# A change to a kernel

A Trainium2 kernel in Tile. Each change is traced through the code before it is run; then its result is given, and at the end why.

## The inputs

From the reference program:

~~~python
D_MODEL = 1024
BATCH = 1
SEQ = 256
DEPTH = 1
DEC_BATCH = 1
DEC_SEQ = 32
PAST_LEN = 256
CHUNK = 64
A_HEADS = 4
A_HEAD_DIM = 256
A_WIDTH = A_HEADS * A_HEAD_DIM
B_HEADS = 8
B_HEAD_DIM = 128
B_WIDTH = B_HEADS * B_HEAD_DIM
IDX_HEADS = 8
IDX_DIM = 64
TOPK_MAX = 256
Q_BLOCK = 16
N_BUCKETS = 32
MAX_DISTANCE = 128
LN_EPS = 1e-5
HEAD_NORM_EPS = 1e-6
DN_ALPHA = (2 * DEPTH) ** 0.25
DN_BETA = (8 * DEPTH) ** -0.25
COL_SIZES = (A_WIDTH, A_WIDTH, A_WIDTH, A_WIDTH, A_WIDTH, A_HEADS, A_HEADS,
             B_WIDTH, B_WIDTH, B_WIDTH, B_WIDTH, IDX_HEADS * IDX_DIM, IDX_DIM, IDX_HEADS,
             D_MODEL, D_MODEL)
IN_COLS = sum(COL_SIZES)
kernel_name = 'hybrid_mlstm_dsa_stream_step'
_drawn_inputs = setup_inputs
def setup_inputs(seed: int = 0) -> dict:
    key = jax.random.key(seed)
    ks = jax.random.split(key, 20)
    nrm = lambda i, shape: jax.random.normal(ks[i], shape, jnp.float32)
    return {
        'x_prompt': nrm(0, (BATCH, SEQ, D_MODEL)),
        'x_sample': nrm(1, (DEC_BATCH, DEC_SEQ, D_MODEL)),
        'cache_k': nrm(2, (DEC_BATCH, PAST_LEN, B_HEADS, B_HEAD_DIM)),
        'cache_v': nrm(3, (DEC_BATCH, PAST_LEN, B_HEADS, B_HEAD_DIM)),
        'cache_idx_k': nrm(4, (DEC_BATCH, PAST_LEN, IDX_DIM)),
        'state_C': nrm(5, (DEC_BATCH, A_HEADS, A_HEAD_DIM, A_HEAD_DIM)) * 0.1,
        'state_n': nrm(6, (DEC_BATCH, A_HEADS, A_HEAD_DIM)) * 0.5,
        'state_m': nrm(7, (DEC_BATCH, A_HEADS)),
        'w_in': nrm(8, (D_MODEL, IN_COLS)) * (D_MODEL ** -0.5),
        'b_gates': jnp.concatenate([0.1 * nrm(9, (A_HEADS,)),
                                    jnp.linspace(3.0, 6.0, A_HEADS, dtype=jnp.float32) + 0.01 * nrm(10, (A_HEADS,))]),
        'a_norm_g': 1.0 + 0.01 * nrm(11, (A_WIDTH,)),
        'w_out_a': nrm(12, (A_WIDTH, D_MODEL)) * (A_WIDTH ** -0.5) * DN_BETA,
        'w_out_b': nrm(13, (B_WIDTH, D_MODEL)) * (B_WIDTH ** -0.5) * DN_BETA,
        'w_o': nrm(14, (D_MODEL, D_MODEL)) * (D_MODEL ** -0.5) * DN_BETA,
        'rel_bias': 0.2 * nrm(15, (N_BUCKETS, B_HEADS)),
        'ln_g': 1.0 + 0.01 * nrm(16, (D_MODEL,)),
        'ln_b': 0.01 * nrm(17, (D_MODEL,)),
    }
def setup_inputs(seed=0):
    import zlib
    import numpy as np
    out = dict(_drawn_inputs(seed))
    spreads = {}
    factors = {'cache_k': 4.35,
     'cache_v': 3.473,
     'cache_idx_k': 3.929,
     'a_norm_g': 8.0,
     'w_out_b': 2.891,
     'rel_bias': 8.0,
     'ln_g': 5.714,
     'ln_b': 5.743}
    for name, (base, spread) in spreads.items():
        noise = np.random.default_rng([zlib.crc32(name.encode()), seed]).standard_normal(out[name].shape)
        drawn = base * np.exp(spread * noise) if base else spread * noise
        out[name] = __import__('jax').numpy.asarray(drawn.astype(out[name].dtype))
    for name, factor in factors.items():
        out[name] = (out[name] * factor).astype(out[name].dtype)
    return out
~~~

## The kernel

This version passes the check below. Parts that the changes do not touch are left out, as marked.

~~~python
from collections import defaultdict
from contextlib import ExitStack
import numpy as np
import concourse.bass as bass
import concourse.tile as tile
from concourse import mybir
from concourse._compat import with_exitstack
F32 = mybir.dt.float32
F32R = mybir.dt.float32r
BF = mybir.dt.bfloat16
AF = mybir.ActivationFunctionType
OP = mybir.AluOpType
AX = mybir.AxisListType
PSUM = bass.MemoryType.PSUM
DRAM = bass.MemoryType.DRAM
D = 1024
TP = 256
TS = 32
T = TP + TS
KT = D // 128
AH, AD = 4, 256
BH, BD = 8, 128
IH, ID = 8, 64
CHUNK = 64
WARM = 18
MID = 4
FIRST = 5
LEAD = T + 128 * FIRST
CALM = 8
PAST = 256
ALPHA = 2.0 ** 0.25
LN_EPS = 1e-5
HEAD_EPS = 1e-6
NREL = 416
REL0 = 287
RUNS = (8, 12, 16, 23, 32, 46, 64, 91)
MASK = -1e30
NOT_ADMISSIBLE = -3.0e38
TAKEN = -3.39e38
TAKEN_LIMIT = -3.2e38
SIZES = [("qa", 1024), ("ka", 1024), ("va", 1024), ("oa", 1024), ("za", 1024), ("ia", 4), ("fa", 4),
         ("qb", 1024), ("kb", 1024), ("vb", 1024), ("zb", 1024), ("qi", 512), ("ki", 64), ("wi", 8),
         ("ga", 1024), ("gb", 1024)]
START = {}
_o = 0
for _n, _s in SIZES:
    START[_n] = _o
    _o += _s
def tile_order():
    order = [("sm", 0)] + [("qi", j) for j in range(4)]
    for h in range(BH):
        order += [("qb", h), ("kb", h)]
    order += [("vb", k) for k in range(KT)]
    for h in range(AH):
        for n in ("qa", "ka"):
            order += [(n, 2 * h), (n, 2 * h + 1)]
    order += [("va", k) for k in range(KT)]
    order += [("zb", j) for j in range(8)]
    for h in range(AH):
        for j in (2 * h, 2 * h + 1):
            order += [("oa", j), ("za", j)]
    for j in range(8):
        order += [("gb", j), ("wb", j)]
    for j in range(8):
        order += [("ga", j), ("wa", j)]
    order += [("wo", k) for k in range(KT)]
    return order
ORDER = tile_order()
NT = len(ORDER)
POS = {t: i for i, t in enumerate(ORDER)}
def ap_of(t, offset, dims):
    return bass.AP(tensor=t.tensor, offset=t.offset + offset, ap=dims)
@with_exitstack
def body(ctx, tc, a, o):
    nc = tc.nc
    pe, act, dve, pool, sp = nc.tensor, nc.scalar, nc.vector, nc.gpsimd, nc.sync
    P = ctx.enter_context(tc.tile_pool(name="keep", bufs=1))
    ps = ctx.enter_context(tc.tile_pool(name="ps", bufs=1, space=PSUM))
    dr = ctx.enter_context(tc.tile_pool(name="dr", bufs=1, space=DRAM))
    ctx.enter_context(tc.manual_schedule())
    def sb(name, shape, dt=F32, tag=None, bufs=1):
        return P.tile(shape, dt, name=name, tag=tag or name, bufs=bufs)
    def bank(name, n=512):
        return ps.tile([128, 512], F32, name=name, tag="side", bufs=6)
    jobs = defaultdict(list)
    procs = []
    def at(slot, fn, *args):
        jobs[slot].append((fn, args))
    def start(slot, gen):
        at(slot, procs.append, gen)
    quads = tuple(slice(32 * i, 32 * i + 32) for i in range(4))
    def carry(out, turned, rows):
        for i in rows:
            for k in range(4):
                pool.tensor_copy(out(quads[k], quads[i]), turned(quads[i], quads[k]))
    store, lazy = {}, {}
    stage = {}
    split = {}
    high = set()
    loaded = set()
    def load_tile(t):
        if t >= NT or t in loaded:
            return
        loaded.add(t)
        stage[t] = sb(f"wst{t}", [128, KT * 128], tag="wst", bufs=8)
        sp.dma_start(stage[t], a["w"][:, t - FIRST])
    def pair(name):
        return (sb(f"wh{name}", [128, KT * 128], F32R, tag="wh", bufs=4),
                sb(f"wl{name}", [128, KT * 128], F32R, tag="wl", bufs=4))
    def split_hi(t):
        if t >= NT or t in high:
            return
        load_tile(t)
        split[t] = pair(t)
        act.copy(split[t][0], stage[t])
        high.add(t)
    def split_lo(t):
        if t >= NT:
            return
        wh, wl = split[t]
        dve.tensor_tensor(wl, stage[t], wh.bitcast(F32), OP.subtract)
    xh = sb("xh", [128, KT, T], F32R)
    xl = sb("xl", [128, KT, T], F32R)
    warm = sb("warm", [128, 256], BF)
    dve.memset(warm, 0.0)
    wp = bank("warm_p")
    def keep_warm(n):
        for _ in range(n):
            pe.matmul(wp[:, :256], lhsT=warm[:, :128], rhs=warm, start=True, stop=True)
    keep_warm(WARM)
    early = sb("early", [128, 2064], tag="v1l")
    bms = early[:, 512:1088].rearrange("p (g t) -> p g t", g=2)
    kiT = early[:, 1088:1376]
    cki = early[:, 1376:1632]
    early2 = sb("early2", [8, NREL + 40], tag="vaT")
    rtab, rbt = early2[:, 0:NREL], early2[:, NREL:]
    lead = [sb(f"wst_k{k}", [128, KT * 128], tag="wst", bufs=8) for k in range(KT)]
    cut = T + 128
    sp.dma_start(lead[0][:, 0:cut], a["first"][:, 0, 0:cut])
    act.dma_start(lead[0][:, cut:LEAD], a["first"][:, 0, cut:])
    for k in range(1, KT):
        sp.dma_start(lead[k][:, 0:LEAD], a["first"][:, k])
    leads = []
    for k in range(KT):
        raw, (wh, wl) = lead[k], pair(f"_k{k}")
        leads.append((wh, wl))
        act.copy(xh[:, k], raw[:, 0:T])
        if k == 0:
# ... lines 149 to 167 left out
    ang = sb("ang", [128, 8])
    at(40, lambda: sp.dma_start(ang, a["a_norm_g"]))
    def bias_table():
        r = rtab
        row = dr.tile([8, 384], F32, name="rrow")
        rows = dr.tile([8, 320], F32, name="rrows")
        scr = dr.tile([128, 8, 384], F32, name="rscr")
        scs = dr.tile([TS, 8, 320], F32, name="rscs")
        pool.tensor_copy(r[:, REL0 - 7:REL0 + 1], rbt[:, 32:40])
        pool.tensor_copy(r[:, REL0 + 1:REL0 + 8], rbt[:, 17:24])
        for i, n in enumerate(RUNS):
            end = RUNS[i + 1] if i < 7 else 288
            pool.tensor_copy(r[:, REL0 - end + 1:REL0 - n + 1], rbt[:, 8 + i:9 + i].to_broadcast([8, end - n]))
            end = min(end, 129)
            pool.tensor_copy(r[:, REL0 + n:REL0 + end], rbt[:, 24 + i:25 + i].to_broadcast([8, end - n]))
            if i == 3:
                yield
# ... lines 185 to 196 left out
        bm = sb("bm", [128, 8, 384], tag="a5")
        store["bm"] = bm
        sp.dma_start(bm[:, :, 0:256], ap_of(scr, 127, [[8 * 384 - 1, 128], [384, 8], [1, 256]]))
        yield
        for i in range(4):
            sp.dma_start(bms[32 * i:32 * i + 32],
                         ap_of(scs, i * 320 + 31, [[8 * 320 - 1, TS], [4 * 320, 2], [1, T]]))
        yield
# ... lines 205 to 216 left out
    def evac_small(p):
        sm = early[:, 1632:1920]
        store["sm"] = sm
        act.copy(sm, p[:, :T])
        at(cur[0] + 1, small_parts)
    def small_parts():
        sm = store["sm"]
        act.copy(kiT[0:64], sm[0:64])
        dve.tensor_copy(kiT[64:128], sm[0:64])
# ... lines 226 to 228 left out
        ig, z = gt[:, 0], gt[:, 1]
        store["gt"] = gt
        store["ig"], store["z"] = ig, z
        act.activation(ig, sm[64:68], AF.Identity, bias=small[:, 0:1])
        dve.tensor_scalar(z, sm[96:100], small[:, 1:2], None, op0=OP.add)
        start(cur[0] + 1, gates())
        procs.append(index_weights())
        at(cur[0] + 3, lambda: sp.dma_start(o["idx_k"], kiT[0:64]))
    def index_weights():
        rows = dr.tile([8, T], F32, name="rwi")
        sp.dma_start(rows, store["sm"][68:76])
        yield
        sp.dma_start(wn, ap_of(rows, 128, [[1, 128], [T, 8], [1, 1]]))
# ... lines 242 to 251 left out
    def gates():
        ig, z = store["ig"], store["z"]
        t = [store["gt"][:, 2 + i] for i in range(4)]
        ones = store["gt"][:, 6]
        dve.memset(store["gt"][:, 5:7], 1.0)
        dve.scalar_tensor_tensor(t[0], z, -1.0, z, op0=OP.mult, op1=OP.max)
        yield
        act.activation(t[1], t[0], AF.Exp, scale=-1.0)
        yield
        dve.tensor_scalar(t[0], t[1], 2.0, None, op0=OP.add)
        yield
        dve.reciprocal(t[0], t[0])
# ... lines 264 to 266 left out
        dve.tensor_mul(t[1], t[0], t[0])
        dve.tensor_scalar(t[2], t[1], 1.0 / 17.0, None, op0=OP.mult)
        for k in range(7, 0, -1):
            dve.scalar_tensor_tensor(t[2], t[2], 1.0 / (2 * k + 1), t[1], op0=OP.add, op1=OP.mult)
            if k % 3 == 0:
                yield
        dve.scalar_tensor_tensor(t[2], t[2], 1.0, t[0], op0=OP.add, op1=OP.mult)
        yield
        dve.tensor_scalar(t[0], z, 0.0, None, op0=OP.min)
        lf = t[1]
        dve.scalar_tensor_tensor(lf, t[2], -2.0, t[0], op0=OP.mult, op1=OP.add)
        yield
        b, m = t[0], t[2]
        dve.tensor_tensor_scan(b[:, :TP], ones[:, :TP], lf[:, :TP], 0.0, op0=OP.mult, op1=OP.add)
        dve.tensor_tensor_scan(b[:, TP:], ones[:, TP:], lf[:, TP:], 0.0, op0=OP.mult, op1=OP.add)
        yield
        dve.tensor_tensor_scan(m[:, :TP], lf[:, :TP], ig[:, :TP], 0.0, op0=OP.add, op1=OP.max)
        dve.tensor_tensor_scan(m[:, TP:], lf[:, TP:], ig[:, TP:], small[:, 2:3], op0=OP.add, op1=OP.max)
        yield
        gt = store["gt"]
        g, emn, wst, u, tail = (gt[:, i] for i in (0, 1, 2, 3, 5))
        ums, dec = tail[:, 0:TS], tail[:, TS:TS + 1]
        dve.tensor_sub(g, ig, b)
        dve.tensor_sub(u, b, m)
        dve.tensor_scalar(ums, u[:, TP:], small[:, 2:3], None, op0=OP.add)
        m_out = sb("m_out", [4, 2])
        dve.tensor_copy(m_out[:, 0:1], m[:, TP - 1:TP])
        dve.tensor_copy(m_out[:, 1:2], m[:, T - 1:T])
        at(cur[0] + 3, lambda: sp.dma_start(o["m"], m_out))
        yield
        act.activation(emn, m, AF.Exp, scale=-1.0)
# ... lines 298 to 302 left out
        rows = dr.tile([6, 4, T], F32, name="rgate")
# ... lines 304 to 320 left out
        act.activation(qscale, qscale, AF.Exp)
        dve.tensor_tensor(wms, wms, smask, OP.add)
        act.activation(wms, wms, AF.Exp, bias=gns[:, 0:1])
        for h in range(AH):
# ... lines 325 to 334 left out
    def evac_qi(j, p):
        act.copy(qis[:, j], p[:, TP:T])
        half = (slice(0, 64), slice(64, 128))
        parts = [(e, slice(t0, t1), slice(c, c + t1 - t0))
                 for e, t0, t1, c in ((0, 64, 128, 128), (0, 128, 256, 0), (1, 64, 256, 192))]
        for e, new, c in parts:
            act.copy(qst[half[e], j, c], p[half[e], new])
        for e, new, c in parts:
            own, other = half[e], half[1 - e]
            dve.tensor_tensor(qst[other, j, c], p[own, new], qst[own, j, c].bitcast(F32), OP.subtract)
    def index():
# ... lines 346 to 348 left out
        for j in range(IH // 2):
            p = [bank(f"ix{j}{e}") for e in range(2)]
            both = p[1][:, 256:384]
            for k in (kih, kil):
                pe.matmul(both, lhsT=qst[:, j, 128:256], rhs=k[:, 0:128],
                          start=(k is kih), stop=(k is kil))
            for e in range(2):
                for k in (kih, kil):
                    pe.matmul(p[e][:, 0:256], lhsT=qst[:, j, 256 * e:256 * e + 128], rhs=k, start=(k is kih), stop=(k is kil))
            for e in range(2):
                h = 2 * j + e
                n = 256 + 128 * e
                r = sb(f"r{h}", [128, 384], tag="lg", bufs=3)
                act.activation(r[:, :n], p[e][:, :n], AF.Relu)
                for c, w in ((slice(0, 256), wn[:, h:h + 1]), (slice(256, 384), wp0[:, j:j + 1]))[:1 + e]:
                    if j == 0 and (e == 0 or c.start):
                        dve.tensor_scalar(acc[:, c], r[:, c], w, None, op0=OP.mult)
                    else:
                        dve.scalar_tensor_tensor(acc[:, c], r[:, c], w, acc[:, c], op0=OP.mult, op1=OP.add)
            yield
            if j == 1:
                q = [bank(f"ixs{par}") for par in range(2)]
                for part in range(2):
                    for par in range(2):
                        r = slice(64 * par, 64 * par + 64)
                        c, keys = ((slice(0, 256), cki[r]), (slice(256, T), kiT[r, TP:T]))[part]
                        for i in range(4):
                            pe.matmul(q[par][32 * i:32 * i + 32, c], lhsT=qis[r, i], rhs=keys, start=True, stop=True)
                for par in range(2):
                    dve.tensor_scalar(srel[par], q[par][:, :T], 0.0, ws[:, par:par + 1], op0=OP.max, op1=OP.mult)
                dve.tensor_tensor(srel[0], srel[0], srel[1], OP.add)
            if j == 2:
                act.copy(accs[0:64], srel[0][64:128])
                pool.tensor_tensor(accs[0:64], accs[0:64], srel[0][0:64], OP.add)
            if j == 3:
                act.copy(srel[1][0:32], accs[32:64])
                pool.tensor_tensor(accs[0:32], accs[0:32], srel[1][0:32], OP.add)
            yield
        for i in range(1, 4):
            act.copy(accs[32 * i:32 * i + 32], accs[0:32])
        odd = sb("odd", [128, 384], tag="lg", bufs=3)
        dve.tensor_copy(odd[64:128, 0:128], acc[0:64, 256:384])
        dve.tensor_tensor(acc[64:128, 256:384], acc[64:128, 256:384], odd[64:128, 0:128], OP.add)
        dve.memset(acc[0:64, 192:256], NOT_ADMISSIBLE)
        top = sb("top", [128, 3, 8])
        for r in range(9):
            if r % 2:
                yield
            for i, (w, rows) in enumerate(((acc[:, 256:384], 128), (acc[:, 0:256], 128), (accs, 128))):
                if r == 8 and i < 2:
                    continue
                tt = top[:rows, i]
                dve.max(tt, w)
                dve.match_replace(w, tt, w, TAKEN)
            yield
        bm = store["bm"]
        dve.memset(acc[0:64, 256:256 + 64], TAKEN)
        dve.memset(acc[0:64, 256 + 64:384], NOT_ADMISSIBLE)
        mk = sb("mk", [128, 384], tag="lg", bufs=3)
        mks = srel[0]
        dve.tensor_scalar(mk, acc, TAKEN_LIMIT, MASK, op0=OP.is_gt, op1=OP.mult)
        dve.tensor_scalar(mks, accs, TAKEN_LIMIT, MASK, op0=OP.is_gt, op1=OP.mult)
        yield
        for h in range(0, 8, 2):
            dve.tensor_tensor(bm[:, h:h + 2], bm[:, h:h + 2], mk[:, None, :].to_broadcast([128, 2, 384]), OP.add)
            if h % 4 == 0:
                yield
        dve.tensor_tensor(bms, bms, mks[:, None, :].to_broadcast([128, 2, T]), OP.add)
        store["masked"] = True
    qbT = sb("qbT", [128, 8, T], tag="a1")
    kbT = sb("kbT", [128, 8, T], tag="a2")
    vn = sb("vn", [128, 2, D], tag="a6")
    vs = sb("vs", [128, 2, 128], tag="v1s")
    xs0 = sb("xs0", [128, KT, TS])
    at(10, lambda: sp.dma_start(xs0, a["first"][:, :, TP:T]))
    cv = sb("cv", [128, 2, D], tag="cv")
    obT = qbT
    def load_cache_k():
        lazy["ckT"] = sb("ckT", [128, 8, PAST], tag="a4")
        sp.dma_start(lazy["ckT"], a["cache_k"])
    at(18, load_cache_k)
    at(22, lambda: sp.dma_start(cv, a["cache_v"]))
    scale = float(np.float32(BD ** -0.5))
    def two_parts(name, src, hi_tag, lo_tag, bufs=1):
        hi, lo = (sb(f"{name}{n}", list(src.shape), F32R, tag=t, bufs=bufs) for n, t in (("h", hi_tag), ("l", lo_tag)))
        act.copy(hi, src)
        dve.tensor_tensor(lo, src, hi.bitcast(F32), OP.subtract)
        return hi, lo
    def three(out, lh, ll, rh, rl, first=True, last=True):
        pe.matmul(out, lhsT=lh, rhs=rh, start=first, stop=False)
        pe.matmul(out, lhsT=lh, rhs=rl, start=False, stop=False)
        pe.matmul(out, lhsT=ll, rhs=rh, start=False, stop=last)
    def sample_logits():
        two = range(2)
        lazy["as"] = q = [bank(f"as{g}") for g in two]
        for c, keys in ((slice(0, 256), lazy["ckT"]), (slice(256, T), kbT[:, :, TP:T])):
            for g in two:
                for i in range(4):
                    h = 4 * g + i
                    pe.matmul(q[g][32 * i:32 * i + 32, c], lhsT=qbT[:, h, TP:T], rhs=keys[:, h], start=True, stop=True)
    def attn_sample():
        while "masked" not in store:
            yield
        two = range(2)
        q = lazy["as"]
        lgs = [sb(f"lgs{g}", [128, 384], tag="lg", bufs=3)[:, :T] for g in two]
        sts = [sb(f"sts{g}", [128, 4], tag="st", bufs=3) for g in two]
        for g in two:
            dve.scalar_tensor_tensor(lgs[g], q[g][:, :T], scale, bms[:, g], op0=OP.mult, op1=OP.add)
            dve.tensor_reduce(sts[g][:, 0:1], lgs[g], axis=AX.X, op=OP.max, negate=True)
        yield
        for lg, st in zip(lgs, sts):
            act.activation(lg, lg, AF.Exp, bias=st[:, 0:1], accum_out=st[:, 2:3])
        yield
        for g in two:
            lg, st = lgs[g], sts[g]
            dve.reciprocal(st[:, 1:2], st[:, 2:3])
            dve.tensor_scalar(lg, lg, st[:, 1:2], None, op0=OP.mult)
            dve.transpose(bms[:, g], lg)
        pts = [sb(f"pst{g}", [128, 384], tag="kw", bufs=2) for g in two]
        for g in two:
            dve.memset(pts[g][:, 256:384], 0.0)
        for g in two:
            pt = pts[g][:, 0:256].rearrange("p (b k) -> p b k", b=2)
            turned = bms[:, g, 0:256].rearrange("p (b k) -> p b k", b=2)
            carry(lambda p, c: pt[p, :, c], lambda p, c: turned[p, :, c], range(4))
            for i in range(4):
                pool.tensor_copy(pts[g][quads[i], 256 + 32 * i:288 + 32 * i], bms[quads[i], g, 256:T])
        yield
        yield
        yield
        yield
        yield
        q = [bank(f"os{g}") for g in two]
        for g in two:
            for b in range(3):
                for i in range(4):
                    c = slice(128 * (4 * g + i), 128 * (4 * g + i) + 128)
                    pe.matmul(q[g][32 * i:32 * i + 32, 0:128],
                              lhsT=pts[g][:, 128 * b + 32 * i:128 * b + 32 * i + 32],
                              rhs=cv[:, b, c] if b < 2 else vs[:, g], start=(b == 0), stop=(b == 2))
        on = [sb(f"on{g}", [128, 128], tag="ba", bufs=2) for g in two]
        for g in two:
            act.copy(on[g], q[g][:, 0:128])
        yield
        p = bank("ost")
        for g in two:
            pe.transpose(p[:, 128 * g:128 * g + 128], on[g], ident)
        act.copy(obT[:, :, TP:T], p[:, 0:256].rearrange("p (h t) -> p h t", h=8))
    def attn(h):
        while "masked" not in store:
            yield
        bm = store["bm"]
        qh, ql = two_parts(f"q{h}", qbT[:, h, 128:256], "qph", "qpl")
        kh, kl = two_parts(f"k{h}", kbT[:, h, 0:256], "kph", "kpl")
        yield
        q = bank(f"al{h}")
        pe.matmul(q[:, 256:384], lhsT=qbT[:, h, 0:128], rhs=kbT[:, h, 0:128], start=True, stop=True)
        three(q[:, 0:256], qh, ql, kh, kl)
        lg = sb(f"lg{h}", [128, 384], tag="lg", bufs=3)
        st = sb(f"st{h}", [128, 8], tag="st", bufs=3)
        dve.scalar_tensor_tensor(lg, q[:, :384], scale, bm[:, h], op0=OP.mult, op1=OP.add)
        parts = (slice(0, 256), slice(256, 384))
        for i, s in enumerate(parts):
            dve.tensor_reduce(st[:, i:i + 1], lg[:, s], axis=AX.X, op=OP.max, negate=True)
        yield
        for i, s in enumerate(parts):
            act.activation(lg[:, s], lg[:, s], AF.Exp, bias=st[:, i:i + 1], accum_out=st[:, 4 + i:5 + i])
        yield
        dve.reciprocal(st[:, 2:4], st[:, 4:6])
        turned = bm[:, h].rearrange("p (c k) -> p c k", c=3)
        for i, s, c in ((0, parts[0], slice(128, 384)), (1, parts[1], slice(0, 128))):
            dve.tensor_scalar(lg[:, s], lg[:, s], st[:, 2 + i:3 + i], None, op0=OP.mult)
            dve.transpose(bm[:, h, c], lg[:, s])
        ptf = sb(f"pt{h}", [128, 384], tag="kw", bufs=2)
        pt3 = ptf.rearrange("p (c k) -> p c k", c=3)
        carry(lambda p, c: pt3[p, :, c], lambda p, c: turned[p, :, c], range(4))
        yield
        yield
        yield
        vh, vl = two_parts(f"v{h}", vn[:, 0, 128 * h:128 * h + 128], "vph", "vpl")
        pt = ptf[:, 256:384]
        ph, pl = (sb(f"pt{n}{h}", [128, 256], F32R, tag="hn", bufs=2) for n in "hl")
        act.copy(ph, ptf[:, 0:256])
        dve.tensor_tensor(pl, ptf[:, 0:256], ph.bitcast(F32), OP.subtract)
        yield
        c = slice(128 * h, 128 * h + 128)
        q = bank(f"av{h}")
        three(q[:, 0:256], vh, vl, ph, pl, last=False)
        pe.matmul(q[:, 128:256], lhsT=vn[:, 1, c], rhs=pt, start=False, stop=True)
        act.copy(obT[:, h, 0:TP], q[:, 0:TP])
    qaT = sb("qaT", [128, 8, T], tag="a3")
    kaT = sb("kaT", [128, 8, T])
    def load_states():
        lazy["stC"] = sb("stC", [128, 4, 2, 257])
        sp.dma_start(lazy["stC"], a["state_C"])
    def load_state():
        lazy["v1h"] = sb("v1h", [128, AH, 2, 258], F32R, tag="cv")
        lazy["v1l"] = sb("v1l", [128, AH, 2, 258], F32R, tag="v1l")
        pool.memset(lazy["v1h"][:, :, :, 256:258].bitcast(F32), 1.0)
        pool.memset(lazy["v1l"][:, :, :, 256:258].bitcast(F32), 0.0)
    at(POS["zb", 7], load_state)
    at(POS["qa", 6], load_states)
    def mlstm(h):
        d = slice(2 * h, 2 * h + 2)
# ... lines 554 to 557 left out
        GT = lazy["GT"]
# ... lines 559 to 592 left out
        for _ in range(4):
            yield
        while "state_done" not in store or cur[0] <= POS["za", 2 * h + 1] + 1:
            yield
        bah, bal = branch_a()
        ba = []
        for vb in range(2):
            ba.append(sb(f"ba{h}{vb}", [128, TP], tag="ba", bufs=2))
            dve.tensor_tensor(ba[vb], hn[:, vb], GT[:, 2 * h + vb, :TP], OP.mult)
        yield
        for vb in range(2):
            j = 2 * h + vb
            act.copy(bah[:, j, :TP], ba[vb])
            dve.tensor_tensor(bal[:, j, :TP], ba[vb], bah[:, j, :TP].bitcast(F32), OP.subtract)
    def k_natural():
        for h in range(AH):
            k = kaT[:, 2 * h:2 * h + 2, 0:TP]
            turned = sb(f"kn{h}", [128, 2, TP], tag="kw", bufs=2)
            for i in range(2):
                dve.transpose(turned[:, i], k[:, i])
            turned = turned.rearrange("p d (b k) -> p b d k", b=2)
            kn = k.rearrange("p b (d k) -> p b d k", d=2)
            for i in range(4):
                carry(lambda p, c: kn[p, :, :, c], lambda p, c: turned[p, :, :, c], (i,))
                yield
    def k_weighted(h):
        if h == 0:
            lazy["kwh"] = sb("kwh", [128, AH, 2, 256], F32R, tag="a1")
            lazy["kwl"] = sb("kwl", [128, AH, 2, 256], F32R, tag="a3")
        kwh, kwl = lazy["kwh"][:, h], lazy["kwl"][:, h]
        for b in range(2):
            k = kaT[:, 2 * h + b, 0:TP]
            act.activation(kwh[:, b], k, AF.Identity, scale=gnat[:, b, 2, h:h + 1])
            dve.scalar_tensor_tensor(kwl[:, b], k, gnat[:, b, 2, h:h + 1], kwh[:, b].bitcast(F32),
                                     op0=OP.mult, op1=OP.subtract)
    def state_prompt(h):
        kwh, kwl, v1h, v1l = (lazy[n][:, h] for n in ("kwh", "kwl", "v1h", "v1l"))
        if h == 0:
            lazy["oc"] = sb("oc_all", [128, AH, 2, 257], tag="a6")
        oc = lazy["oc"][:, h]
        for kd in range(2):
            p = ps.tile([128, 512], F32, name=f"c{h}{kd}", tag="proj", bufs=2)
            k = slice(128 * kd, 128 * kd + 128)
            for b in range(2):
                pe.matmul(p[:, :258], lhsT=kwh[:, b, k], rhs=v1h[:, b], start=(b == 0), stop=False)
                pe.matmul(p[:, :258], lhsT=kwh[:, b, k], rhs=v1l[:, b], start=False, stop=False)
                pe.matmul(p[:, :258], lhsT=kwl[:, b, k], rhs=v1h[:, b], start=False, stop=(b == 1))
            act.copy(oc[:, kd], p[:, :257])
            if h == AH - 1:
                act.dma_start(o["C_prompt"][:, h, kd:kd + 1], oc[:, kd:kd + 1])
        if h < AH - 1:
            act.dma_start(o["C_prompt"][:, h], oc)
    def branch_a():
        if "bah" not in lazy:
            lazy["bah"] = sb("bah", [128, 8, T], F32R, tag="a1")
            lazy["bal"] = sb("bal", [128, 8, T], F32R, tag="a6")
        return lazy["bah"], lazy["bal"]
    def head_norm(h, num, emn, **kw):
# ... lines 651 to 662 left out
        dve.tensor_mul(d0, d1, d1)
        dve.scalar_tensor_tensor(d0, d0, HEAD_EPS, ag[:, :, 1], op0=OP.mult, op1=OP.add)
        pool.tensor_tensor(d1, d0, mhalf[:, :n], OP.pow)
        yield
# ... lines 667 to 670 left out
    def sample_scores():
        lazy["ss"] = s = bank("ss")
        for h in range(AH):
            for kd in range(2):
                pe.matmul(s[32 * h:32 * h + 32, 0:TS], lhsT=kaT[:, 2 * h + kd, TP:T], rhs=qaT[:, 2 * h + kd, TP:T],
                          start=(kd == 0), stop=(kd == 1))
    def mlstm_sample():
# ... lines 678 to 685 left out
        for h in range(AH):
            dve.tensor_tensor(qs[:, 2 * h:2 * h + 2], q3[:, 2 * h:2 * h + 2],
                              qscale[:, h:h + 1, :].to_broadcast([128, 2, TS]), OP.mult)
        yield
        yield
# ... lines 691 to 700 left out
        num = bank("ns")
        pe.matmul(num[:, :257], lhsT=sw, rhs=v1[:, :257], start=True, stop=False)
        for kd in range(2):
            for h in range(AH):
# ... lines 705 to 707 left out
        kw = sb("kws", [128, 256], tag="sw", bufs=2)
        dve.tensor_scalar(kw, kn.rearrange("p d k -> p (d k)"), gns[:, 2:3], None, op0=OP.mult)
        yield
        for kd in range(2):
            p = [bank(f"cs{h}{kd}") for h in range(AH)]
            for h in range(AH):
                pe.matmul(p[h][:, :257], lhsT=kw[quads[h], 128 * kd:128 * kd + 128], rhs=v1[quads[h], :257],
                          start=True, stop=True)
            for h in range(AH):
                dve.scalar_tensor_tensor(stC[:, h, kd], stC[:, h, kd], decb[:, h:h + 1], p[h][:, :257],
                                         op0=OP.mult, op1=OP.add)
            yield
        store["state_done"] = True
        at(cur[0] + 2, lambda: sp.dma_start(o["C_sample"], stC))
        while cur[0] <= POS["za", 7] + 6:
            yield
        turned = qs.rearrange("p (d h) t -> p d (h t)", d=2)
        hT = hn[:, 0].rearrange("p (d k) -> p d k", d=2)
        for vb in range(2):
            dve.transpose(turned[:, vb], hT[:, vb])
        carry(lambda p, c: hT[p, :, c], lambda p, c: turned[p, :, c], range(4))
        for _ in range(4):
            yield
        GT = lazy["GT"]
        bah, bal = branch_a()
        ba = sb("bas", [128, 2, 4, TS], tag="ba", bufs=2)
        for vb in range(2):
            dve.tensor_tensor(ba[:, vb], hT[:, vb].rearrange("p (h t) -> p h t", h=4),
                              GT[:, vb:8:2, TP:T], OP.mult)
        yield
        for vb in range(2):
            act.copy(bah[:, vb:8:2, TP:T], ba[:, vb])
            dve.tensor_tensor(bal[:, vb:8:2, TP:T], ba[:, vb], bah[:, vb:8:2, TP:T].bitcast(F32), OP.subtract)
    mhalf = sb("mhalf", [128, 3])
    at(20, lambda: dve.memset(mhalf, -0.5))
    tmp_sig = {}
    def halves(hi, lo, j, v):
        act.copy(lazy[hi][:, j], v)
        dve.tensor_tensor(lazy[lo][:, j], v, lazy[hi][:, j].bitcast(F32), OP.subtract)
    def natural_copies(dst, p):
        for i in (2, 0, 1, 3):
            act.copy(dst[:, i // 2, 512 * (i % 2):512 * (i % 2) + 512], p[i])
    def evac(t, p):
        n, j = ORDER[t]
        if p is None:
            return
        q = None if n == "va" else p[:, :T]
        if n == "sm":
            evac_small(p)
        elif n == "qi":
            evac_qi(j, p)
        elif n == "qb":
            act.copy(qbT[:, j], q)
        elif n == "kb":
            act.copy(kbT[:, j], q)
            if j == BH - 1:
                at(t + 3, lambda: sp.dma_start(o["k"], kbT))
        elif n == "vb":
            act.copy(kaT[:, j], q)
            dve.transpose(qaT[:, j], kaT[:, j])
# ... lines 768 to 772 left out
            if j == KT - 1:
                for i in range(4):
                    for k in range(4):
                        pool.tensor_copy(vs[quads[i], :, quads[k]], qaT[quads[k], i:8:4, TP:T])
                at(t + 9, lambda: sp.dma_start(o["v"][0:TP].rearrange("(b p) c -> p b c", p=128), vn[:, 0:2]))
                for g in range(2):
                    at(t + 9, lambda g=g: sp.dma_start(
                        ap_of(o["v"], TP * D + 512 * g, [[128, 4], [D, TS], [1, 128]]), vs[:, g]))
        elif n == "qa":
# ... lines 782 to 790 left out
        elif n == "zb":
# ... lines 792 to 797 left out
            dve.tensor_tensor(sg, sg, obT[:, j], OP.mult)
            at(t + 2, halves, "bbh", "bbl", j, sg)
        elif n == "oa":
            if j == 0:
# ... lines 802 to 806 left out
            dve.scalar_tensor_tensor(sg, q, ang[:, j:j + 1], sg, op0=OP.mult, op1=OP.mult)
            dve.tensor_tensor(lazy["GT"][:, j], lazy["GT"][:, j], sg, OP.mult)
        elif n in ("gb", "ga"):
            sg = sb(f"sg{t}", [128, T], tag="sg", bufs=3)
            act.activation(sg, q, AF.Sigmoid)
            tmp_sig[n, j] = sg
        elif n == "wb":
            if j == 0:
                lazy["mB"] = sb("mB", [128, 8, T], tag="a3")
            dve.tensor_tensor(lazy["mB"][:, j], q, tmp_sig["gb", j], OP.mult)
        elif n == "wa":
            if j == 0:
                lazy["mxh"] = sb("mxh", [128, 8, T], F32R, tag="a4")
                lazy["mxl"] = sb("mxl", [128, 8, T], F32R, tag="a2")
                lazy["mxs"] = sb("mxs", [128, 8, TS])
            sg = tmp_sig["ga", j]
            dve.tensor_tensor(sg, q, sg, OP.mult)
            dve.tensor_tensor(sg, sg, lazy["mB"][:, j], OP.add)
            pool.tensor_copy(lazy["mxs"][:, j], sg[:, TP:T])
            halves("mxh", "mxl", j, sg)
    def moving(n):
        if n == "wb":
            return lazy["bbh"], lazy["bbl"]
        if n == "wa":
            return lazy["bah"], lazy["bal"]
        return xh, xl
    def product(t, side):
        n, j = ORDER[t]
        if n == "wo":
            natural(t, 0)
            side()
            natural(t, 1)
            return None
        if n == "va":
            return values(t, n, j, side)
        h, l = moving(n)
        wh, wl = split.pop(t)
        p = out_bank(t)
        for k in range(KT):
            if k == MID:
                side()
            c = slice(128 * k, 128 * k + 128)
            pe.matmul(p[:, :T], lhsT=wh[:, c], rhs=h[:, k], start=(k == 0), stop=False)
            pe.matmul(p[:, :T], lhsT=wh[:, c], rhs=l[:, k], start=False, stop=False)
            pe.matmul(p[:, :T], lhsT=wl[:, c], rhs=h[:, k], start=False, stop=(k == KT - 1))
        if (n, j) == ("vb", KT - 1):
            sample_logits()
        return p
    def values(t, n, k, side):
        if k == 0:
            b = [bank(f"{n}p{i}") for i in range(3)]
            lazy["vp"] = b[:2] + [out_bank(t) for _ in range(2)] + b[2:]
        banks = lazy["vp"]
        wh, wl = split.pop(t)
        for i in range(4):
            if i == 2:
                side()
            r = slice(128 * (i // 2), 128 * (i // 2) + 128)
            c = slice(512 * (i % 2), 512 * (i % 2) + 512)
            pe.matmul(banks[i], lhsT=xh[:, k, r], rhs=wh[:, c], start=(k == 0), stop=False)
            pe.matmul(banks[i], lhsT=xh[:, k, r], rhs=wl[:, c], start=False, stop=False)
            pe.matmul(banks[i], lhsT=xl[:, k, r], rhs=wh[:, c], start=False, stop=(k == KT - 1))
        if k % 4 == 3:
            for kk in range(k - 3, k + 1):
                w = stage[t - k + kk].rearrange("p (i c) -> p i c", i=4)
                for i in range(4):
                    pe.matmul(banks[4][32 * i:32 * i + 32, 0:256], lhsT=xs0[:, kk], rhs=w[:, i],
                              start=(kk == 0), stop=(kk == KT - 1))
        if k < KT - 1:
            return None
        sample_scores()
        return banks
    def natural(t, rows, columns=(0, 1)):
        k = t - POS["wo", 0]
        if k == 0:
            lazy["yp", rows] = [bank(f"yn{rows}{c}") for c in range(2 if rows < 2 else 1)]
        wh, wl = split[t]
        h, l = lazy["mxh"], lazy["mxl"]
        first, last = k == 0, k == KT - 1
        three_ = ((h, wh), (h, wl), (l, wh))
        if rows < 2:
            r = slice(128 * rows, 128 * rows + 128)
            for c in columns:
                p = lazy["yp", rows][c]
                c = slice(512 * c, 512 * c + 512)
                for i, (x, w) in enumerate(three_):
                    pe.matmul(p, lhsT=x[:, k, r], rhs=w[:, c], start=first and i == 0, stop=last and i == 2)
            return
        p, = lazy["yp", rows]
        for q in range(4):
            pe.matmul(p[32 * q:32 * q + 32, 0:256], lhsT=lazy["mxs"][:, k], rhs=stage[t][:, 256 * q:256 * q + 256],
                      start=first, stop=last)
    def out_bank(t):
        if t < FIRST:
            return bank(f"pj{t}")
        return ps.tile([128, 512], F32, name=f"pj{t}", tag="proj", bufs=2)
    def first_products():
        p = [out_bank(t) for t in range(FIRST)]
        for k, (wh, wl) in enumerate(leads):
            for tiles in ((0,), (1, 2, 3, 4)) if k == 0 else (range(FIRST),):
                for w, x in ((wh, xh), (wh, xl), (wl, xh)):
                    for t in tiles:
                        new = slice(CHUNK if ORDER[t][0] == "qi" else 0, T)
                        pe.matmul(p[t][:, new], lhsT=w[:, 128 * t:128 * t + 128], rhs=x[:, k, new],
                                  start=(k == 0 and w is wh and x is xh), stop=(k == KT - 1 and w is wl))
        return p
    def load_tail():
        lazy["xn"] = sb("xn", [128, 2, D], tag="vaT")
        sq = sb("sq", [128, 4, 256], tag="stC")
        lazy["zs"], lazy["gs"], lazy["bs"], lazy["xs"] = (sq[:, i] for i in range(4))
        lazy["bst"] = sb("bst", [128, 2, 2, 6], tag="sg", bufs=3)
        lazy["bss"] = sb("bss", [128, 4, 6])
        sp.dma_start(lazy["xn"], a["x_nat"][0:TP].rearrange("(b p) c -> p b c", p=128))
        sp.dma_start(lazy["xs"], ap_of(a["x_nat"], TP * D, [[256, 4], [D, TS], [1, 256]]))
    def load_affine():
        lazy["z"] = sb("z_", [128, 2, D], tag="xl")
        gb = sb("lngb", [128, 2, D], tag="xh")
        lazy["g"], lazy["b"] = gb[:, 0], gb[:, 1]
        for n, src in (("g", "ln_g"), ("b", "ln_b")):
            sp.dma_start(lazy[n], ap_of(a[src], 0, [[0, 128], [1, D]]))
            for q in range(4):
                sp.dma_start(lazy[n + "s"][32 * q:32 * q + 32], ap_of(a[src], 256 * q, [[0, 32], [1, 256]]))
    at(POS["ga", 3], load_tail)
    at(POS["wo", 0], load_affine)
    def statistics(b, r, records):
        mv = sb(f"mv{b}", [128, 2])
        nr = sb(f"nr{b}", [128, 2])
        dve.bn_aggr(mv[r], records)
        dve.tensor_scalar(mv[r, 1:2], mv[r, 1:2], LN_EPS, None, op0=OP.add)
        pool.tensor_tensor(nr[r, 1:2], mv[r, 1:2], mhalf[r, 0:1], OP.pow)
        return mv, nr
    def finish():
        z, zs, bst, bss = lazy["z"], lazy["zs"], lazy["bst"], lazy["bss"]
        g, be = lazy["g"], lazy["b"]
        def residual(b, c):
            half = slice(512 * c, 512 * c + 512)
            dve.scalar_tensor_tensor(z[:, b, half], lazy["xn"][:, b, half], ALPHA, lazy["yp", b][c],
                                     op0=OP.mult, op1=OP.add)
            dve.bn_stats(bst[:, b, c], z[:, b, half])
        def centred(b):
            mv, nr = statistics(b, slice(0, 128), bst[:, b].rearrange("p a b -> p (a b)"))
            dve.scalar_tensor_tensor(z[:, b], z[:, b], mv[:, 0:1], g, op0=OP.subtract, op1=OP.mult)
            return nr[:, 1:2]
        def scaled(b, rs):
            for c in (slice(0, 512), slice(512, 1024)):
                dve.scalar_tensor_tensor(z[:, b, c], z[:, b, c], rs, be[:, c], op0=OP.mult, op1=OP.add)
        def put(b, c):
            c = slice(512 * c, 512 * c + 512)
            sp.dma_start(o["y"][128 * b:128 * b + 128, c], z[:, b, c])
        late = range(NT - 4, NT)
        for rows in (0, 2, 1):
            for c in range(2 if rows < 2 else 1):
                for t in late if rows < 2 else range(POS["wo", 0], NT):
                    natural(t, rows, (c,))
        for c in range(2):
            residual(0, c)
        rs = centred(0)
        p, = lazy["yp", 2]
        r = slice(96, 128)
        dve.scalar_tensor_tensor(zs, lazy["xs"], ALPHA, p[:, 0:256], op0=OP.mult, op1=OP.add)
        dve.bn_stats(bss[:, 3], zs)
        for q in range(3):
            dve.tensor_copy(bss[r, q], bss[32 * q:32 * q + 32, 3])
        mv, nr = statistics(2, r, bss[r].rearrange("p a b -> p (a b)"))
        for q in range(4):
            pool.tensor_copy(nr[32 * q:32 * q + 32, 0:1], mv[r, 0:1])
        for q in range(3):
            pool.tensor_copy(nr[32 * q:32 * q + 32, 1:2], nr[r, 1:2])
        scaled(0, rs)
        for c in range(2):
            put(0, c)
        residual(1, 0)
        dve.scalar_tensor_tensor(zs, zs, nr[:, 0:1], lazy["gs"], op0=OP.subtract, op1=OP.mult)
        dve.scalar_tensor_tensor(zs, zs, nr[:, 1:2], lazy["bs"], op0=OP.mult, op1=OP.add)
        sp.dma_start(ap_of(o["y"], TP * D, [[256, 4], [D, TS], [1, 256]]), zs)
        residual(1, 1)
        rs = centred(1)
        state_prompt(1)
        scaled(1, rs)
        for c in range(2):
            put(1, c)
        for h in range(2, AH):
            state_prompt(h)
    start(FIRST + 3, index())
    s0 = POS["vb", 7] + 4
    start(s0 - 2, attn_sample())
    for h in range(BH):
        start(s0 + 2 + (5 * h) // 2, attn(h))
    for h in range(AH):
        start(POS["za", 2 * h + 1] - 4, mlstm(h))
    start(POS["zb", 0], mlstm_sample())
    start(POS["gb", 6], k_natural())
    for h in range(AH):
        at(POS["wo", 0] + h, k_weighted, h)
    at(POS["wo", 0] + 3, state_prompt, 0)
    cur = [0]
    def side():
        for fn, args in jobs.pop(cur[0], []):
            fn(*args)
        for g in list(procs):
            if next(g, StopIteration) is StopIteration:
                procs.remove(g)
    def free_from(i):
        n, j = ORDER[i - 8]
        return POS[n, j | 3] if n == "va" else 0
    first = first_products()
    for t in (FIRST, FIRST + 1):
        split_hi(t)
        split_lo(t)
    split_hi(FIRST + 2)
    held = {FIRST: (0, 1), FIRST + 1: (2,), FIRST + 2: (3,), FIRST + 3: (4,)}
    for t in range(FIRST, NT - 4):
        cur[0] = t
        for i in range(FIRST, t + 10):
            if free_from(i) <= t:
                load_tile(i)
        if FIRST < t < CALM:
            evac(t - 1, prev)
        for i in held.get(t, ()):
            evac(i, first[i])
        if t < CALM:
            split_hi(t + 3)
        split_lo(t + 2)
        if t >= CALM:
            evac(t - 1, prev)
            split_hi(t + 3)
        prev = product(t, side)
    split_lo(NT - 2)
    split_hi(NT - 1)
    split_lo(NT - 1)
    finish()
    assert not procs and not jobs, (procs, jobs)
def constants():
    cst = np.zeros((128, 160), np.float32)
    i = np.arange(128)
    cst[i, i] = 1.0
    s, l = np.meshgrid(i, i, indexing="ij")
    cst[:, 128:160] = np.tile(np.where(s > l, MASK, 0.0)[:TS, :TS], (4, 1))
    return cst
def pack_weights(x, w_in, w_out_a, w_out_b, w_o):
# ... lines 1047 to 1049 left out
    for t, (n, j) in enumerate(ORDER):
        if n == "sm":
            cols = ((0, "ki", 64), (64, "ia", 4), (68, "wi", 8), (96, "fa", 4))
            for at, src, size in cols:
                w[:, t, :, at:at + size] = (w_in[:, START[src]:START[src] + size]
                                            .reshape(KT, 128, size).transpose(1, 0, 2))
            continue
# ... lines 1057 to 1069 left out
def kernel(x_prompt, x_sample, cache_k, cache_v, cache_idx_k, state_C, state_n, state_m,
# ... lines 1071 to 1077 left out
    rb = f(rel_bias).T
    st = np.concatenate([f(state_C)[0], f(state_n)[0][:, :, None]], axis=2)
    first, w = pack_weights(x, f(w_in), f(w_out_a), f(w_out_b), f(w_o))
    ins = {
# ... lines 1082 to 1099 left out
    for name, v in ins.items():
        arrays["in_" + name] = v
        a[name] = nc.dram_tensor("in_" + name, v.shape, mybir.dt.from_np(v.dtype), kind="ExternalInput").ap()
    for name, shape in outs.items():
        o[name] = nc.dram_tensor("out_" + name, shape, F32, kind="ExternalOutput").ap()
# ... lines 1105 to 1109 left out
    k = r["k"].transpose(2, 1, 0)
    v = r["v"].reshape(T, BH, BD)
    ki = r["idx_k"].T
    cp = r["C_prompt"].transpose(1, 2, 0, 3).reshape(4, 256, 257)
    cs = r["C_sample"].transpose(1, 2, 0, 3).reshape(4, 256, 257)
    m = r["m"]
    return tuple(c(t[None]) for t in (
        y[:TP], y[TP:], k[:TP], v[:TP], ki[:TP], cp[:, :, :256], cp[:, :, 256], m[:, 0],
        k[TP:], v[TP:], ki[TP:], cs[:, :, :256], cs[:, :, 256], m[:, 1]))
~~~

## The check

Each version is built for the chip and then run in the instruction-level simulator with its race detector on. The run must end, and the outputs must be finite and agree with the reference within bounds. A version can fail by a data race, a semaphore race, a deadlock, NaN or inf, wrong values, a read of memory that it has not written, or a refusal by the build. The simulator fills memory that was never written with NaN and refuses most reads of bytes that still belong to an earlier tile. Tile gives a tile its slot at its first write; tiles of one tag take their slots in the order in which the code first writes them, while other ready work may be reordered; a deadlock over slots is found when the kernel is built.

## Change 1, to the kernel above

~~~diff
--- before.py
+++ after.py
@@ -50,7 +50,8 @@
     order = [("sm", 0)] + [("qi", j) for j in range(4)]
     for h in range(BH):
         order += [("qb", h), ("kb", h)]
-    order += [("vb", k) for k in range(KT)]
+        if h == 3:
+            order += [("vb", j) for j in range(8)]
     for h in range(AH):
         for n in ("qa", "ka"):
             order += [(n, 2 * h), (n, 2 * h + 1)]
@@ -93,7 +94,7 @@
         for i in rows:
             for k in range(4):
                 pool.tensor_copy(out(quads[k], quads[i]), turned(quads[i], quads[k]))
-    store, lazy = {}, {}
+    store, lazy, masked = {}, {}, []
     stage = {}
     split = {}
     high = set()
@@ -392,7 +393,7 @@
         dve.memset(acc[0:64, 192:256], NOT_ADMISSIBLE)
         top = sb("top", [128, 3, 8])
         for r in range(9):
-            if r % 2:
+            if r % 2 or r in (2, 4):
                 yield
             for i, (w, rows) in enumerate(((acc[:, 256:384], 128), (acc[:, 0:256], 128), (accs, 128))):
                 if r == 8 and i < 2:
@@ -408,13 +409,13 @@
         mks = srel[0]
         dve.tensor_scalar(mk, acc, TAKEN_LIMIT, MASK, op0=OP.is_gt, op1=OP.mult)
         dve.tensor_scalar(mks, accs, TAKEN_LIMIT, MASK, op0=OP.is_gt, op1=OP.mult)
+        dve.tensor_tensor(bms, bms, mks[:, None, :].to_broadcast([128, 2, T]), OP.add)
+        masked.append("sample")
         yield
         for h in range(0, 8, 2):
             dve.tensor_tensor(bm[:, h:h + 2], bm[:, h:h + 2], mk[:, None, :].to_broadcast([128, 2, 384]), OP.add)
-            if h % 4 == 0:
-                yield
-        dve.tensor_tensor(bms, bms, mks[:, None, :].to_broadcast([128, 2, T]), OP.add)
-        store["masked"] = True
+            masked.extend((h, h + 1))
+            yield
     qbT = sb("qbT", [128, 8, T], tag="a1")
     kbT = sb("kbT", [128, 8, T], tag="a2")
     vn = sb("vn", [128, 2, D], tag="a6")
@@ -447,7 +448,7 @@
                     h = 4 * g + i
                     pe.matmul(q[g][32 * i:32 * i + 32, c], lhsT=qbT[:, h, TP:T], rhs=keys[:, h], start=True, stop=True)
     def attn_sample():
-        while "masked" not in store:
+        while "sample" not in masked:
             yield
         two = range(2)
         q = lazy["as"]
@@ -496,7 +497,7 @@
             pe.transpose(p[:, 128 * g:128 * g + 128], on[g], ident)
         act.copy(obT[:, :, TP:T], p[:, 0:256].rearrange("p (h t) -> p h t", h=8))
     def attn(h):
-        while "masked" not in store:
+        while h not in masked:
             yield
         bm = store["bm"]
         qh, ql = two_parts(f"q{h}", qbT[:, h, 128:256], "qph", "qpl")
@@ -849,8 +850,6 @@
             pe.matmul(p[:, :T], lhsT=wh[:, c], rhs=h[:, k], start=(k == 0), stop=False)
             pe.matmul(p[:, :T], lhsT=wh[:, c], rhs=l[:, k], start=False, stop=False)
             pe.matmul(p[:, :T], lhsT=wl[:, c], rhs=h[:, k], start=False, stop=(k == KT - 1))
-        if (n, j) == ("vb", KT - 1):
-            sample_logits()
         return p
     def values(t, n, k, side):
         if k == 0:
@@ -988,7 +987,8 @@
         for h in range(2, AH):
             state_prompt(h)
     start(FIRST + 3, index())
-    s0 = POS["vb", 7] + 4
+    s0 = POS["kb", 7] + 4
+    at(s0 - 3, sample_logits)
     start(s0 - 2, attn_sample())
     for h in range(BH):
         start(s0 + 2 + (5 * h) // 2, attn(h))
~~~

### Trace

1. The diff, hunk by hunk.
 - `tile_order`: the eight `vb` tiles move from after `kb7` to after `kb3`.
 - `store, lazy, masked`: a new Python list.
 - `index`, top-k loop: two more yields, at r = 2 and r = 4.
 - `index`, tail: the `bms` mask add moves ahead of the `bm` adds and is published as "sample". Heads are published in pairs, with a yield after each pair.
 - `attn_sample` and `attn` wait on `masked` (tags `lg`, `st`, `kw`; buffers `bm`, `bms`).
 - `product`: the `sample_logits()` call is removed.
 - The bottom: `s0` comes from `kb7`, and `sample_logits` runs in slot `s0 - 3` (two `side` banks).

2. Positions. `sm` is 0 and `qi` is 1 to 4. Old: `qb0` 5, `kb0` 6, ..., `qb7` 19, `kb7` 20, `vb0..7` 21 to 28, `qa0` 29. New: `qb0..kb3` take 5 to 12, `vb0..7` 13 to 20, `qb4` 21, `kb4` 22, ..., `qb7` 27, `kb7` 28, `qa0` 29. All 24 tiles stay inside 5..28, so `NT` and every position from 29 on keep their values. `s0` is 28 + 4 = 32, as before. `pack_weights` walks `for t, (n, j) in enumerate(ORDER)`, so the host packing follows the list; its body is partly left out. `first_products` covers only t < 5, which is unchanged.

3. Does `sample_logits` read the last q and k before they are written? It reads `qbT[:, h, TP:T]`, `kbT[:, :, TP:T]` and `lazy["ckT"]`. In trip t = 29, `evac(28)` issues `act.copy(kbT[:, 7], q)` before `product(29, side)`. `qb7` is tile 27, evacuated in trip 28. `ckT` is created and loaded by the job at 18. In `side` of slot 29 all three writes precede the reads in program order, and Tile makes the waits. Leaving the call in `product` at `vb7` (now 20) would have run it before `kb4..7`; the removal avoids that.

4. The call now sits in the middle of product 29, at `k == MID`. Could its `start=True` matmuls disturb the open accumulation? The product's bank is tag `proj`, and `as0`/`as1` are tag `side`. The Trainium skill's PSUM page limits a first matmul's clear to its own bank and written quadrants. Inside one `as` bank, columns 0:256 and then 256:288 of a quadrant are each a single start-and-stop matmul. Clearing bits leaves the earlier data in place, so nothing is lost.

5. Banks. `side` has six buffers. The `ix` and `ixs` banks belong to the early part of `index`; `as0` and `as1` are taken at slot 29 and read at the first pass of `attn_sample` that gets beyond `while "sample" not in masked`. No other printed `side` allocation falls between 29 and that pass. `lazy["as"]` is set at slot 29, and `attn_sample` starts at 30, so the name exists.

6. Slots of `index`. Let U be any yields in the left-out head of `index`. It starts at 8; the j loop yields eight times, so r = 0 runs at 16+U. Old yields in the r loop: nine after plus four before, giving 29+U for the tail. New: two more, 31+U. At 31+U `mk`, `mks` and the `bms` add are issued and "sample" is appended. Heads 0,1 follow at 32+U, 2,3 at 33+U, 4,5 at 34+U and 6,7 at 35+U. Old publication of everything: 30+U first pair, 31+U the second and third, 32+U the last pair, `bms` and the flag.

7. Can `attn(h)` use an unmasked `bm[:, h]`? `masked.extend((h, h + 1))` stands after the add for that pair, and `while h not in masked: yield` guards each head. The add writes only `bm[:, h:h + 2]`, while an earlier head transposes into its own `bm[:, h, c]`; the regions differ and both are on DVE. "sample" never equals an integer. The moved `bms` add reads `mks`, written just above, and `bms` is filled by `bias_table`, whose printed DMA comes from an earlier process; its remaining lines are left out.

8. Tag `lg`, three buffers: is there a slot cycle? The order is now `mk`, `lgs0`, `lgs1`, `lg0`, while `mk` is read until 35+U. At 31+U, `mk` holds one slot; `odd` and the last `r` were finished before the r loop, so `lgs0` and `lgs1` fit. Their last reads, `dve.transpose(bms[:, g], lg)`, come at 33+U. `attn(0)` starts at max(34, 32+U) and first writes `lg0` one slot later, 35 for U = 0. By then both `lgs` slots have had their last readers issued. For U = 2, `lg0` falls in 35 = 33+U, but `attn_sample` stands earlier in `procs`, so its transposes come first.

9. With U = 4, `attn(0)` and `attn(1)` both begin at 36 and want `lg` at 37; `lgs0` and `lgs1` are done there, so the pair fits while `mk` lives to 39. `attn(2)` starts at 39 and writes at 40. For U = 0, even strict rotation onto `mk`'s slot works, since `index` issues its last add at 35 ahead of `attn(0)`. No cycle appears.

10. Tag `kw`, two buffers. `pts0/1` are written at 33+U and read by PE at 38+U. `attn(0)` first writes `pt0` on Pool three slots after its start: 37 for U = 0. Pool then waits for matmuls issued one slot later. Those matmuls need the `pts` copies, already ahead on Pool, and `cv`/`vs`, filled long before. PE's product 37 and 38 use weight splits from ACT and DVE. Printed DVE work before those matmuls needs no later Pool result: `attn(0)`'s copies of `pt0` are consumed only at slot 40. Before the change `pts` came one slot later and the gap was wider. The wait is finite. Tag `st`: the `sts` reads end at 33+U, so three buffers suffice.

11. Moving `vb` earlier. `evac(vb0)` now runs in trip 14 instead of 22: it writes `kaT[:, j]` and `qaT[:, j]` (tag `a3`), and later `vn` (tag `a6`) and `vs` (tag `v1s`). Does an earlier tile still hold `a3`, `a6` or `v1s` then? `index` still reads `qst`, `kih` and `kil` at about slot 14 and later; their allocations are in left-out lines. The printed early tiles use `v1l`, `vaT`, `a5`, `a1`, `a2`, `a4` and others, none of these three. The printed lines show no holder; the unseen tags remain the exposure.

12. Later users of the same bytes. `qa` evacuates from trip 30, after `vb7` (trip 21), and the copies into `vs` from `qaT` are issued in trip 21. The `o["v"]` jobs land in slot 20 + 9 = 29, registered in trip 21, and `vn` and `vs` are complete by then. `o["k"]` lands in 28 + 3 = 31, registered in trip 29; `kbT` is held by `attn` well past that, and its next tile in `a2` would wait for the DMA. None of these jobs is placed in a past slot or beyond the last one, so none is left in `jobs` at the final assertion.

13. Values. The mask adds touch the same elements once, in another order of instructions; the extra yields split no `max`/`match_replace` pair. `mk` covers [128, 384] as before. No shape, dtype or engine is new, and space does not grow.

14. Weighing. The riskiest visible access is the `lg` reuse while `mk` is live; it closes through the `lgs` transposes at 33+U preceding `lg0`. The read of `kbT[:, 7]` closes through `evac(28)` before `side` of slot 29. What remains is a possible slot deadlock on `a3`/`a6` through unseen tiles, which no printed line supports. The forecast is a pass.

Verdict before the run: it passes the check (chance of passing: 83 in 100).

### Result

The version passed the check.

## Why change 1 passed

A near version read memory that it had not written, or went out of bounds:

~~~text
RuntimeError: Attempt to read data for sbuf tensor kbT_189 (id: 57) accessed memory that's uninitialized
~~~

From that version to this one:

~~~diff
--- before.py
+++ after.py
@@ -851,6 +851,4 @@
             pe.matmul(p[:, :T], lhsT=wh[:, c], rhs=l[:, k], start=False, stop=False)
             pe.matmul(p[:, :T], lhsT=wl[:, c], rhs=h[:, k], start=False, stop=(k == KT - 1))
-        if (n, j) == ("kb", BH - 1):
-            sample_logits()
         return p
     def values(t, n, k, side):
@@ -991,4 +989,5 @@
     start(FIRST + 3, index())
     s0 = POS["kb", 7] + 4
+    at(s0 - 3, sample_logits)
     start(s0 - 2, attn_sample())
     for h in range(BH):
~~~

The most exposed place is the new time at which `sample_logits` reads `kbT[:, :, TP:T]`. `kb7` is now the last of the reordered tiles, position 28. A tile's result reaches `kbT` only one trip later: trip 29 runs `evac(t - 1, prev)`, which issues `act.copy(kbT[:, j], q)` for j = 7, and then `prev = product(t, side)`.

With `s0 = POS["kb", 7] + 4` equal to 32, `at(s0 - 3, sample_logits)` places the matmuls in slot 29, inside `side`. That is after the copy in program order, and Tile adds the wait.

The near version called `sample_logits()` at the end of `product` for `("kb", BH - 1)`, in trip 28, before any code had written head 7 of `kbT`. Its message names this tensor: "sbuf tensor kbT_189 ... accessed memory that's uninitialized". The message gives no index; head 7 follows from the code. Tile orders accesses as the code writes them and cannot order a read after a write that comes later.

Each masked head is guarded likewise: `masked.extend((h, h + 1))` follows that pair's add, and `while h not in masked` holds the reader.

On a chip. No chip run of this version is shown, and a pass in the simulator leaves that open.

The trace in hindsight. The forecast was right. Step 3 decided it: `evac(28)` precedes `side` in trip 29, and this is the ordering that the near version lacked. Step 7 closes the per-head mask reads.

The recount agrees: `kb7` 28, `s0` 32, top-k tail at 31+U, `lg0` at 35 and `pt0` at 37 for U = 0.

Steps 6, 8, 9 and 10 carry an unknown U from the left-out head of `index`. Step 11 relies on unseen allocations and on an unseen write of `vn`. The result settles the doubts about a slot deadlock on `a3`, `a6`, `lg` and `kw` for this version only; it gives no value for U.

To carry over. When tiles are reordered in a software-pipelined loop, check that a consumer tied to the last tile runs after that tile's evacuation, which here comes one trip after its product, and not at the end of the product itself.
